# A change to a kernel

A Trainium2 kernel in raw Bass. Each change is traced through the code before it is run; then its result is given, and at the end why.

## The inputs

From the reference program:

~~~python
D_MODEL = 1024
BATCH = 1
SEQ = 1024
DEPTH = 1
DEC_BATCH = 8
DEC_SEQ = 1
PAST_LEN = 8192
PAGE_SIZE = 128
D_MIX = D_MODEL
D_CONV = D_MIX // 2
D_RET = D_MIX - D_CONV
RET_HEADS = 4
RET_HD = D_RET // RET_HEADS
CONV_WIDTH = 31
CONV_BUF = CONV_WIDTH - 1
RET_CHUNK = 128
ROPE_BASE = 10000.0
N_EXPERTS = 64
TOP_K = 6
N_GROUPS = 8
TOPK_GROUPS = 4
D_EXPERT = D_MODEL // 4
D_SHARED = D_EXPERT
ROUTED_SCALE = 2.5
MOE_BLOCK = 128
EPS = 1e-6
D_IN = 2 * D_CONV + 4 * D_RET
kernel_name = 'hybrid_conv_retention_moe_step'
F32 = jnp.float32
_drawn_inputs = setup_inputs
def setup_inputs(seed: int = 0) -> dict:
    key = jax.random.key(seed)
    ks = jax.random.split(key, 32)
    nrm = jax.random.normal
    D = D_MODEL
    return {
        'x_prompt': nrm(ks[0], (BATCH, SEQ, D), F32),
        'x_sample': nrm(ks[1], (DEC_BATCH, DEC_SEQ, D), F32),
        'c_prompt': nrm(ks[2], (BATCH, D), F32),
        'c_sample': nrm(ks[3], (DEC_BATCH, D), F32),
        'state_conv': 0.5 * nrm(ks[4], (DEPTH, DEC_BATCH, CONV_BUF, D_CONV), F32),
        'state_ret': 4.0 * nrm(ks[5], (DEPTH, DEC_BATCH, RET_HEADS, RET_HD, RET_HD), F32),
        'w_ada': 0.5 * D ** -0.5 * nrm(ks[6], (DEPTH, D, 6 * D), F32),
        'b_ada': 0.02 * nrm(ks[7], (DEPTH, 6 * D), F32),
        'g_mix': 1.0 + 0.02 * nrm(ks[8], (DEPTH, D), F32),
        'g_ffn': 1.0 + 0.02 * nrm(ks[9], (DEPTH, D), F32),
        'w_in': D ** -0.5 * nrm(ks[10], (DEPTH, D, D_IN), F32),
        'conv_w': CONV_WIDTH ** -0.5 * nrm(ks[11], (DEPTH, CONV_WIDTH, D_CONV), F32),
        'conv_b': 0.02 * nrm(ks[12], (DEPTH, D_CONV), F32),
        'conv_norm_g': 1.0 + 0.02 * nrm(ks[13], (DEPTH, D_CONV), F32),
        'conv_norm_b': 0.02 * nrm(ks[14], (DEPTH, D_CONV), F32),
        'ret_norm_g': 1.0 + 0.02 * nrm(ks[15], (DEPTH, D_RET), F32),
        'ret_norm_b': 0.02 * nrm(ks[16], (DEPTH, D_RET), F32),
        'w_out': D_MIX ** -0.5 * nrm(ks[17], (DEPTH, D_MIX, D), F32),
        'w_router': D ** -0.5 * nrm(ks[18], (DEPTH, D, N_EXPERTS), F32),
        'router_bias': 0.01 * nrm(ks[19], (DEPTH, N_EXPERTS), F32),
        'w1': D ** -0.5 * nrm(ks[20], (DEPTH, N_EXPERTS, D, D_EXPERT), F32),
        'w3': D ** -0.5 * nrm(ks[21], (DEPTH, N_EXPERTS, D, D_EXPERT), F32),
        'w2': D_EXPERT ** -0.5 * nrm(ks[22], (DEPTH, N_EXPERTS, D_EXPERT, D), F32),
        'ws1': D ** -0.5 * nrm(ks[23], (DEPTH, D, D_SHARED), F32),
        'ws3': D ** -0.5 * nrm(ks[24], (DEPTH, D, D_SHARED), F32),
        'ws2': D_SHARED ** -0.5 * nrm(ks[25], (DEPTH, D_SHARED, D), F32),
        'g_final': 1.0 + 0.02 * nrm(ks[26], (D,), F32),
    }
def setup_inputs(seed=0):
    import zlib
    import numpy as np
    out = dict(_drawn_inputs(seed))
    spreads = {}
    factors = {'g_mix': 2.864,
     'conv_norm_g': 4.073,
     'conv_norm_b': 6.124,
     'ret_norm_b': 5.031,
     'g_final': 7.669,
     'conv_b': 3.279,
     'ret_norm_g': 2.783}
    for name, (base, spread) in spreads.items():
        noise = np.random.default_rng([zlib.crc32(name.encode()), seed]).standard_normal(out[name].shape)
        drawn = base * np.exp(spread * noise) if base else spread * noise
        out[name] = __import__('jax').numpy.asarray(drawn.astype(out[name].dtype))
    for name, factor in factors.items():
        out[name] = (out[name] * factor).astype(out[name].dtype)
    return out
~~~

## The kernel

This version passes the check below. Parts that the changes do not touch are left out, as marked.

~~~python
import math
import numpy as np
import concourse.bass as bass
import concourse.mybir as mybir
from concourse.alu_op_type import AluOpType as ALU
from contextlib import ExitStack
P = 128
D = 1024
KT = D // P
SEQ, NS = 1024, 8
TP = SEQ // P
NT = TP + 1
ROWS = NT * P
DC, DR, H, HD = 512, 512, 4, 128
# ... lines 15 to 17 left out
NE, NG, PER, TOPG, TOPK = 64, 8, 8, 4, 6
# ... lines 19 to 22 left out
TOKENS = SEQ + NS
# ... lines 24 to 48 left out
QUARTERS = ()
# ... lines 50 to 53 left out
NU = len(QUARTERS) // 4
assert NU % 2 == 1 and all(len({x for x, _ in QUARTERS[4 * u:4 * u + 4]}) < 3 for u in range(NU))
TABLE = 10 * P
NOWHERE = 4 * TABLE
NX = NU
# ... lines 59 to 69 left out
LCAP = -(-(max(CAPS) + P * ROUNDS) // 32) * 32
SW = D * NS // P
WE = KT * 2 * DE + FT * D
LAST_COLS = 2 * P + NS
GROUP = 3
SHARED_AT = tuple(8 + 4 * n for n in range(NT))
# ... lines 76 to 81 left out
        self.eng, self.sem, self.base, self.k = eng, sem, 0, 0
# ... lines 83 to 85 left out
    def link(self, ins):
        self.add(ins)
        self.eng.wait_ge(self.sem, self.base + self.k)
    def at(self, base):
        self.base, self.k = base, 0
def build(nc, t, out):
    with ExitStack() as ctx:
        def sb(name, shape, dt=F32):
            return ctx.enter_context(nc.sbuf_tensor(name, shape, dt))
        def sem(name):
            return ctx.enter_context(nc.semaphore(name))
# ... lines 97 to 100 left out
        h_scaled, h_ready, x_posed, hT_ready, ub_done, ua_done, uq_done, uk_done, uv_done, ug_done, sig_ready = (
            sem(n) for n in "h_scaled h_ready x_posed hT_ready ub_done ua_done uq_done uk_done uv_done ug_done sig_ready".split())
        glu_ready, q_rot, k_rot, v_ready, sg_ready, glu_posed, win_ready, q_posed, qT_ready, k_posed, kT_ready = (
            sem(n) for n in "glu_ready q_rot k_rot v_ready sg_ready glu_posed win_ready q_posed qT_ready k_posed kT_ready".split())
        scores_done, sm_ready, kd_ready, ret_done, S_ready, conv_ready, win_shifted, sum1_done, cen_ready = (
            sem(n) for n in "scores_done sm_ready kd_ready ret_done S_ready conv_ready win_shifted sum1_done cen_ready".split())
        sq_ready, sum2_done, std_c, cnorm_ready, catA_part, gn_var, gn_std, gn_ready, ret_ready, ret_posed = (
            sem(n) for n in "sq_ready sum2_done std_c cnorm_ready catA_part gn_var gn_std gn_ready ret_ready ret_posed".split())
        catB_ready, wout_done, y_gated, x2_ready, norm2_ssq, norm2_std, x2_stored, h2_ready, h2_stored, h2_posed = (
            sem(n) for n in "catB_ready wout_done y_gated x2_ready norm2_ssq norm2_std x2_stored h2_ready h2_stored h2_posed".split())
        h2T_ready, router_done, score_ready, topk_done, cvec_in, cvec_ready, glu_last_out = (
            sem(n) for n in "h2T_ready router_done score_ready topk_done cvec_in cvec_ready glu_last_out".split())
        newconv_out, newret_out, s0_in, sconv_in, s_pe, s_act, s_dve, s_rows_stored = (
            sem(n) for n in "newconv_out newret_out s0_in sconv_in s_pe s_act s_dve s_rows_stored".split())
        h2T_stored, sh_w1_in, sh_up, sh_silu, sh_hid, sh_downs, sh_copied = (
            sem(n) for n in "h2T_stored sh_w1_in sh_up sh_silu sh_hid sh_downs sh_copied".split())
        sh_in, sh_stored = ([sem(f"{n}{g}") for g in range(2)] for n in ("sh_in", "sh_stored"))
# ... lines 118 to 120 left out
        vmask_ready, state_mm, state_upd, disp_in, pos_done, table_filled, spare_in = (
            sem(n) for n in "vmask_ready state_mm state_upd disp_in pos_done table_filled spare_in".split())
        dest_ready, slots_out, slot_in, slot_posed, slot_ready, rank_ready, rank_posed, line_ready, shw_in = (
            sem(n) for n in "dest_ready slots_out slot_in slot_posed slot_ready rank_ready rank_posed line_ready shw_in".split())
        xgT_ready, rounds_posed, h_done, silu_ready, hid_ready, hid_posed, hidT_ready, y_done, y_evac = (
            sem(n) for n in "xgT_ready rounds_posed h_done silu_ready hid_ready hid_posed hidT_ready y_done y_evac".split())
        x3_ready, fin_ssq, fin_std, dve_step, pool_step = (
            sem(n) for n in "x3_ready fin_ssq fin_std dve_step pool_step".split())
        pool_free, sp_free, x2_in, sample_in, x3s_ready, sample_ready = (
            sem(n) for n in "pool_free sp_free x2_in sample_in x3s_ready sample_ready".split())
        ada_in = [sem(f"ada_in{r}") for r in range(4)]
        win_in = [sem(f"win_in{g}") for g in range(6)]
        ring_in = [sem(f"ring_in{r}") for r in range(RING + 1)]
        acc_in = [win_in[0], win_in[1]] + [win_in[2 + i // 2] for i in range(TP - 2)]
# ... lines 135 to 148 stand in the diff
        h2T_rows = scratch("h2T_rows", ((TP - 2) * P, D))
        sh_rows_s = scratch("sh_rows_s", (NS, D))
        W = sb("W", [P, KT * 3072 + KT * D])
# ... lines 152 to 176 left out
        shw = W[:, 0:WE]
        ring = [W[:, WE * (r + 1):WE * (r + 2)] for r in (3, 1, 0, 2)] + [shw]
        assert RING == 4
# ... lines 180 to 186 stand in the diff
        odd_s = W[:, WE + TP * D + SW:WE + TP * D + 2 * SW]
        sh_s = W[:, WE + TP * D + 2 * SW:WE + TP * D + 3 * SW]
        ident = sb("ident", [P, P])
# ... lines 190 to 197 left out
        toks = sb("toks", [P, NT])
        list_val = sb("list_val", [P, TOPK, 2])
        list_row = sb("list_row", [P, 8], I32)
# ... lines 201 to 204 left out
        mods = sb("mods", [P, 5, D])
        A_m, B_m, gt_m, A_f, B_f = (mods[:, v, :] for v in range(5))
        gret = sb("gret", [P, 2, DR])
# ... lines 208 to 223 left out
        k_d = sb("k_d", [P, DR])
# ... lines 225 to 228 left out
        kT = sb("kT", [P, H, P])
        sm = sb("sm", [P, H, P])
        S = sb("S", [P, H, HD])
# ... lines 232 to 236 left out
        xr = sb("xr", [P, D])
# ... lines 238 to 257 left out
        ssq_f, std_f, rstd_f = ([tk[:, 16 * v + i:16 * v + i + 1] for i in range(NT)] for v in range(3))
        eq_k = rt2[:, 0:TOPK * NE].rearrange("p (k e) -> p k e", k=TOPK)
        U = [ctx.enter_context(nc.psum_tensor(f"U{i}", [P, 512], F32)) for i in range(2)]
        X = ctx.enter_context(nc.psum_tensor("X", [P, D], F32))
        T0 = ctx.enter_context(nc.psum_tensor("T0", [P, 512], F32))
        R = ctx.enter_context(nc.psum_tensor("R", [P, D], F32))
        R2 = ctx.enter_context(nc.psum_tensor("R2", [P, 512], F32))
        Xk = X[:, :].rearrange("p (k n) -> p k n", k=KT)
        T4 = T0[:, :].rearrange("p (h n) -> p h n", h=4)
        inner, cross = (R[:, 512 * i:512 * i + 512].rearrange("p (h n) -> p h n", h=H) for i in range(2))
        Us = U[0][:, 256:512]
        logits_s = Us[0:NS, 0:NE]
        R24 = R2[:, :].rearrange("p (h n) -> p h n", h=4)
        Rk = R[:, :].rearrange("p (k n) -> p k n", k=KT)
        sh_h2T = [W[:, WE + GROUP * D * g:WE + GROUP * D * (g + 1)].rearrange("p (t k n) -> p t k n", t=GROUP, k=KT) for g in range(2)]
        flat_qT, flat_S, flat_o, flat_win = (x[:, :, :].rearrange("p h n -> p (h n)") for x in (qT, S, o_t, win))
        sh_hidT = ((flat_qT, flat_S), (flat_o, flat_win), (sig, rt2))
# ... lines 275 to 281 stand in the diff
        hsil, hid = sg[:, 0:DE], sg[:, DE:2 * DE]
        hidT = glu[:, 0:DE].rearrange("p (f n) -> p f n", f=FT)
# ... lines 284 to 291 left out
        lists = k_d[:, 0:128].rearrange("p (c j a) -> p c j a", c=2, a=2)
        more, more_tok = k_d[:, 128:130], k_d[:, 132:140].rearrange("p (q a) -> p q a", q=4)
        disp = cv[:, :, :].rearrange("p c n -> p (c n)")
# ... lines 295 to 308 stand in the diff
        ORDER = (GB, GA, GV, GQ, GG, GK)
        ADA_AT = {(0, GQ): (8,), (0, GG): (9, 10), (0, GK): (11, 12, 13, 14), (1, GB): (15, 16, 17, 18), (1, GA): (19, 20, 21, 22, 23)}
        BANK = {GB: 0, GA: 1, GV: 0, GQ: 1, GG: 0, GK: 1}
        def floor(n):
            return max(n, 0) if isinstance(n, int) else n
        def scores_of(m):
            if isinstance(m, int):
                return sc_2[:, m % 2, :]
            return sc_2[:, bass.ds((m + 4) % 2, 1), :].rearrange("p a e -> p (a e)")
# ... lines 318 to 321 left out
        def in_pieces(rows):
            return rows.rearrange("b (c n) -> (b c) n", n=SW)
        def sh_width(g):
            return LAST_COLS if g == 2 else GROUP * P
        def sh_pair(g, f):
            return sh_pairs[f if g > 0 else 0]
        def sh_rows(n):
            return NS if n == TP else P
        block = ctx.enter_context(nc.Block())
        @block.sync
        def _(sp):
# ... lines 333 to 345 left out
            sp.dma_start(ident[:, :], t["ident"]).then_inc(c_in, 16)
            for p in range(4):
                load_ada(p)
            for j in range(4):
                cols = slice(256 * j, 256 * j + 256)
                rows = t["b_ada"].rearrange("a (v n) -> a v n", v=6)[0:1, :, cols]
                sp.dma_start(ada_bias[32 * j:32 * j + 32], rows.to_broadcast([32, 6, 256])).then_inc(bada_in, 16)
# ... lines 353 to 365 left out
            for o, n in ((mean_w, "mean_w"), (maskT, "maskT"), (rows_c, "rows_c"), (lt, "lt"), (tri, "tri"), (counts, "list_base"),
                         (toks, "toks"), (dcol, "dcol")):
# ... lines 368 to 370 left out
            def load_next(i):
# ... lines 372 to 374 left out
                else:
                    sp.dma_start(x_t[:, :], t["x_prompt"][0][bass.ds((i + 1) * P, P), :]).then_inc(x_in, 16)
            def load_rope(i):
                sp.wait_ge(k_rot, i + 1)
# ... lines 379 to 385 stand in the diff
                if isinstance(j, int) and j == 0:
                    sp.wait_ge(start_act, 2)
# ... lines 388 to 390 left out
                sp.dma_start(xr[:, :], t["x_prompt"][0][bass.ds(j * P, P), :]).then_inc(xr_in, 16)
# ... lines 392 to 406 left out
            for v, m in ((2, 2), (3, 4), (4, 3)):
                sp.dma_start(mods[:, v, :], everywhere(mod_rows[0:1, D * m:D * m + D])).then_inc(modv_in, 16)
            sp.dma_start(gret[:, 0, :], everywhere(t["ret_norm_g"][0:1, :])).then_inc(modv_in, 16)
            sp.dma_start(gret[:, 1, :], everywhere(t["ret_norm_b"][0:1, :])).then_inc(modv_in, 16)
            sp.dma_start(w_out[:, :, :], t["w_out"][0].rearrange("(k p) n -> p k n", p=P)).then_inc(wout_in, 16)
            sp.dma_start(list_tab.rearrange("(b r) a -> b (r a)", b=NE), t["list_pad"].rearrange("(b r) a -> b (r a)", b=NE)).then_inc(table_filled, 16)
            load_residual(0)
            load_rope(1)
# ... lines 415 to 422 stand in the diff
                load_residual(i - 1)
                store_h2T(i - 2)
                load_rope(i)
            sp.wait_ge(h_ready, TP)
            sp.dma_start(mods[0:NS, 0, :], mod_rows[1:9, D:2 * D]).then_inc(smod_in, 16)
            sp.dma_start(mods[0:NS, 1, :], mod_rows[1:9, 0:D]).then_inc(smod_in, 16)
# ... lines 429 to 437 left out
            def pieces(rows):
                return [(slice(32 * j, 32 * j + NS), rows[:, QW * j:QW * j + QW]) for j in range(4)]
            def load_shared(x, name, done):
                sp.dma_start(shw[:, KT * DE * x:KT * DE * (x + 1)].rearrange("p (k n) -> p k n", k=KT),
                             t[name][0].rearrange("(k p) n -> p k n", p=P)).then_inc(done, 16)
            def load_group(g):
                sp.wait_ge(h2T_stored, 16 * (TP - 2))
                for x in range(GROUP):
                    at = (GROUP * g + x) * P
                    sp.dma_start(sh_h2T[g][:, x, :, :].rearrange("p k n -> p (k n)"), h2T_rows[at:at + P, :]).then_inc(sh_in[g], 16)
# ... lines 448 to 451 left out
            sp.dma_start(own_row, t["own_row"]).then_inc(sconv_in, 16)
            sp.dma_start(gret_s, t["ret_norm_rows"]).then_inc(sconv_in, 16)
# ... lines 454 to 460 stand in the diff
            sp.wait_ge(h2_ready, TP - 1)
            sp.dma_start(h2_rows[(TP - 2) * P:(TP - 1) * P, :], xr[:, :]).then_inc(h2_stored, 16)
            for o, m in ((gates_s, 2), (As, 4), (Bs, 3)):
                for rows, piece in pieces(mod_rows[1:9, D * m:D * m + D]):
                    sp.dma_start(o[rows, :], piece).then_inc(smod_in, 16)
            load_group(1)
            load_residual(TP - 1)
            def load_up(e, r, x):
                sp.dma_start(ring[r][:, KT * DE * x:KT * DE * (x + 1)], t[("w1", "w3")[x]][0][bass.ds(e, 1)].rearrange(
                    "a (p k) n -> p (a k n)", p=P)).then_inc(ring_in[r], 16)
            def load_down(e, r):
                sp.dma_start(ring[r][:, KT * 2 * DE:],
                             t["w2"][0][bass.ds(e, 1)].rearrange("a (p f) n -> p (a f n)", p=P)).then_inc(ring_in[r], 16)
# ... lines 474 to 477 left out
            sp.wait_ge(x_posed, NT)
            sp.dma_start(gt_f, everywhere(mod_rows[0:1, 5 * D:6 * D])).then_inc(x2_in, 16)
            sp.wait_ge(s_dve, S_GLU)
            for c in range(CT):
                sp.dma_start(out["new_conv_sample"][0][:, CW - 2, P * c:P * c + P], glu_s[32 * c:32 * c + NS, :]).then_inc(newconv_out, 16)
# ... lines 483 to 489 stand in the diff
                sp.dma_start(piece, h2_s[rows, :]).then_inc(s_rows_stored, 16)
            sp.wait_ge(catA_part, 4 * TP)
# ... lines 492 to 498 left out
            sp.wait_ge(x2_stored, 16 * TP)
# ... lines 500 to 514 left out
            sp.wait_ge(slots_out, 16 * TOPK * NT)
# ... lines 516 to 524 left out
            for s in range(4, NE):
                if s == SLOT.index(RING):
# ... lines 527 to 529 left out
            with sp.Fori(0, ROUNDS) as rd:
                with sp.If(rd < rounds):
                    with sp.Fori(0, NE) as s:
                        b = rd * NE + s
                        sp.wait_ge(scattered[1], 16 * ODD)
                        sp.wait_ge(scattered[0], 16 * EVEN + 16 * b)
                        sp.sem_inc(sp_free, 1)
                        sp.wait_ge(y_done, NX + b)
                        sp.sem_inc(sp_free, 1)
                        e = sp.value_load(line_i[0:1, bass.ds(s, 1)], min_val=0, max_val=NE - 1)
                        c = sp.value_load(caps_i[0:1, bass.ds(s, 1)], min_val=0, max_val=max(CAPS))
                        rows = list_tab[bass.ds(e * LCAP + c + rd * P, P), :]
                        sp.dma_start(more, rows).then_inc(more_in, 16)
                        for i in range(4):
                            sp.dma_start(more_tok[32 * i:32 * i + 32], rows.rearrange("(q t) a -> t q a", q=4)).then_inc(more_in, 16)
# ... lines 545 to 556 stand in the diff
                sp.dma_start(g_s[rows], t["g_final"].rearrange("(c n) -> c n", n=SW)).then_inc(sample_in, 16)
            sp.wait_ge(scattered[0], 16 * EVEN + 16 * NE * rounds)
            sp.sem_inc(sp_free, 1)
            sp.wait_ge(scattered[1], 16 * ODD)
            sp.dma_start(acc_s, in_pieces(acc_rows[SEQ:TOKENS, :])).then_inc(sample_in, 16)
            sp.dma_start(odd_s, in_pieces(acc_rows[TABLE + SEQ:TABLE + TOKENS, :])).then_inc(sample_in, 16)
            sp.dma_start(sh_s, in_pieces(sh_rows_s)).then_inc(sample_in, 16)
            for i in range(TP):
                sp.dma_start(acc_t[i], acc_rows[P * i:P * i + P, :]).then_inc(acc_in[i], 16)
                sp.dma_start(odd_t[i], acc_rows[TABLE + P * i:TABLE + P * i + P, :]).then_inc(acc_in[i], 16)
            for i in range(TP):
                sp.wait_ge(fin_ready, i + 1)
                sp.dma_start(out["y_prompt"][0][P * i:P * i + P, :], acc_t[i]).then_inc(fin_stored, 16)
            sp.wait_ge(sample_ready, 1)
            sp.dma_start(in_pieces(out["y_sample"][:, 0, :]), acc_s).then_inc(fin_stored, 16)
            sp.wait_ge(fin_stored, 16 * NT)
# ... lines 573 to 575 left out
        def _(pe):
            mm, tr = nc.tensor.matmul, nc.tensor.transpose
# ... lines 578 to 635 left out
            def state_product(n):
                half, h = n // H, n % H
                rows = slice(32 * h, 32 * h + NS)
# ... lines 639 to 641 left out
            def sh_up_part(g, f, x, first=0, past=KT):
# ... lines 643 to 647 left out
                for k in range(first, past):
                    at = KT * DE * x + DE * k + P * f
                    rows = last_h2T[:, k, :] if g == 2 else sh_h2T[g][:, :, k, :]
# ... lines 651 to 653 left out
            def sh_down(n):
                g, at, rows = min(n // GROUP, 2), P * (n % GROUP), sh_rows(n)
# ... lines 656 to 956 left out
            for x in range(1, NX):
                await_weights(x)
                up(x, parts_of(x), x % 2)
                if x in SHARED_AT:
                    sh_down(SHARED_AT.index(x))
                down(x - 1, parts_of(x - 1))
                hidden_trans(x)
                if x == 3:
                    pe.wait_ge(rounds_posed, 1)
                    mm(U[0][0:1, 0:NE], rounds_c[0:NE, :], ident[0:NE, 0:NE], start=True, stop=True).then_inc(rounds_posed, 1)
            down(NX - 1, parts_of(NX - 1))
# ... lines 968 to 970 left out
            with pe.Fori(0, ROUNDS) as rd:
                with pe.If(rd < rounds):
                    with pe.Fori(0, NE) as s:
                        b = rd * NE + s
                        pe.wait_ge(ring_in[0], 48 * SLOT.count(0) + 48 + 48 * b)
                        up(NX + b, ring_0, 0)
# ... lines 977 to 992 stand in the diff
            nc.scalar.activation(xr[0:9, :], xr[0:9, :], ACT.Silu).then_inc(start_act, 1)
            act.wait_ge(start_act, 1)
            act.wait_ge(start_pe, 1)
            act.wait_ge(state_zero, 1)
            nc.scalar.activation(cT[:, :, 0:9], X[:, 0:16 * KT].rearrange("p (k n) -> p k n", k=KT)[:, :, 0:9],
# ... lines 998 to 1011 left out
            def norm2(m, n, squares=junk2):
                act.wait_ge(x2_ready, m + 1)
                act.wait_ge(k_rot, n)
                nc.scalar.activation(squares, xr[:, :], ACT.Square, accum_out=ssq2).then_inc(norm2_ssq, 1)
# ... lines 1016 to 1093 left out
            nc.scalar.activation(A_m, X[:, :], ACT.Copy).then_inc(start_act, 1)
            act.wait_ge(start_pe, 3)
            for c in range(2):
                nc.scalar.activation(B_m[:, 512 * c:512 * c + 512], U[c][:, :], ACT.Copy).then_inc(start_act, 1)
# ... lines 1098 to 1109 left out
            nc.scalar.activation(sig_s, U[0][:, 128:256], ACT.Sigmoid).then_inc(s_act, 1)
            nc.scalar.activation(v_s, U[1][:, 0:128], ACT.Copy)
            nc.scalar.activation(sg_s, U[1][:, 128:256], ACT.Silu).then_inc(s_act, 1)
            retention_part(T4, k_posed, TP, kT[:, :, :], kT_ready)
            retention_part(U[1][:, 384:512], s_pe, S_POSED, qT_s, s_act)
            def sh_silu_part(g, f):
# ... lines 1116 to 1126 stand in the diff
            act.wait_ge(s_dve, S_GN_VAR)
            nc.scalar.activation(gstd_s, mv_s[:, 1:2], ACT.Sqrt, bias=eps_c[:, 0:1]).then_inc(s_act, 1)
            act.wait_ge(gn_var, TP)
# ... lines 1130 to 1136 left out
            retention_part(T0[:, 0:128].rearrange("p (h b) -> p h b", h=H)[:, :, 0:NS], s_pe, S_RET_POSED, cat_s[:, CT:, 0:NS], s_act)
# ... lines 1138 to 1146 left out
            nc.scalar.activation(T0[:, P:2 * P], T0[:, 0:P], ACT.Sqrt, bias=eps_c[:, 0:1]).then_inc(std_c, 1)
# ... lines 1148 to 1159 left out
            norm2(TP - 1, TP, junk)
            h2T_copy(TP - 1, last_h2T[:, :, P:2 * P], Rk)
            score(TP - 1)
# ... lines 1163 to 1171 stand in the diff
                nc.scalar.activation(hsil, U[1][:, 0:DE], ACT.Silu).then_inc(silu_ready, 1)
# ... lines 1173 to 1184 stand in the diff
                with act.If(rd < rounds):
                    with act.Fori(0, NE) as s:
                        blk_silu(rd * NE + s + NX)
            def last_sum(i, x, ready, n):
                act.wait_ge(ready, n)
                nc.scalar.activation(junk[:, 0:x.shape[1]], x, ACT.Square, accum_out=ssq_f[i]).then_inc(fin_ssq, 1)
# ... lines 1191 to 1194 left out
            act.wait_ge(fin_ssq, 1)
            for i in range(TP):
                last_sum(i, acc_t[i], x3_ready, i + 1)
                act.wait_ge(fin_ssq, i + 2)
                last_norm(i, ssq_f[i])
            act.wait_ge(rows_summed, 17)
            last_norm(TP, T0[:, 0:1])
        @block.vector
        def _(dve):
# ... lines 1204 to 1220 left out
            def ada_vector(x):
# ... lines 1222 to 1225 left out
                ins = v.tensor_tensor(o, R[:, 512 * (x % 2):512 * (x % 2) + 256], ada_bias[:, VECTOR[x], :], ALU.add)
                if VECTOR[x] in (1, 4):
                    link(ins)
                    ins = v.scalar_tensor_tensor(o, o, 1.0, ada_gain[:, VECTOR[x] // 4, :], ALU.add, ALU.mult)
# ... lines 1230 to 1240 left out
            def rotate(o, bank, done, i):
# ... lines 1242 to 1244 left out
                half = [P, H, HD // 2]
# ... lines 1246 to 1251 left out
            def conv(first, last):
                ins = None
                for w in range(first, last):
                    for c in range(CT):
                        if w == 0:
                            ins = v.tensor_scalar(cv[:, c, :], win[:, c, 0:P], cw[:, c, 0:1], cvec[:, c:c + 1], ALU.mult, ALU.add)
                        else:
                            dve.wait_ge(dve_step, own.base + conv_step[c])
                            ins = v.scalar_tensor_tensor(cv[:, c, :], win[:, c, w:w + P], cw[:, c, w:w + 1], cv[:, c, :],
# ... lines 1261 to 1283 left out
            def groups_kept(m, scores):
# ... lines 1285 to 1291 left out
                for g in range(NG):
                    ins = v.max(top8s[:, PER * g:PER * g + PER], sel[:, PER * g:PER * g + PER])
# ... lines 1294 to 1344 left out
            def body(i, front=True, tail=True, route=True, nxt=True, lag=True, late=True):
# ... lines 1346 to 1372 left out
                if tail:
# ... lines 1374 to 1384 left out
                    for h in range(H):
                        ins = v.scalar_tensor_tensor(S[:, h, :], S[:, h, :], float(GAMMA[h] ** P), R24[:, h, :], ALU.mult, ALU.add)
                    link(ins)
                    ins = v.tensor_tensor(o_t[:, :, :], o_t[:, :, :], inner, ALU.add)
                    ins.then_inc(S_ready, 1)
                    dve.wait_ge(S_ready, j + 1)
                if tail:
                    for h in range(H):
                        ins = v.bn_stats(bn[:, h, :], o_t[:, h, :])
                    link(ins)
                    v.memset(scrap[:, :], 0.0)
                    for h in range(H):
                        ins = v.bn_aggr(mv[:, h, :], bn[:, h, :])
# ... lines 1398 to 1404 left out
                if tail:
                    dve.wait_ge(gn_std, j + 1)
                    link(v.reciprocal(gstd[:, :], gstd[:, :]))
                    for h in range(H):
                        ins = v.tensor_scalar(o_t[:, h, :], o_t[:, h, :], mv[:, h, 0:1], gstd[:, h:h + 1], ALU.subtract, ALU.mult)
# ... lines 1410 to 1450 left out
            def sample_rows():
# ... lines 1452 to 1456 left out
                half = [P, 2, HD // 2]
# ... lines 1458 to 1475 left out
            def sample_cross():
                dve.wait_ge(s_pe, S_CROSS)
                for half in range(2):
                    ins = v.tensor_tensor(cross_all[:, 4 * half:4 * half + 4], U[half][:, :].rearrange("p (b e) -> p b e", b=4),
# ... lines 1480 to 1517 left out
            def sh_hid_part(g, f):
                dve.wait_ge(sh_up, 4 * g + 2 * f + 2)
# ... lines 1520 to 1536 stand in the diff
                s0 = S0[:, 4 * half:4 * half + 4, h, :]
                v.scalar_tensor_tensor(s0, s0, float(GAMMA[h]), R[:, 512 * (n % 2):512 * (n % 2) + 512].rearrange("p (b e) -> p b e", b=4),
                                       ALU.mult, ALU.add).then_inc(state_upd, 1)
            def transposed(n, z, r):
                dve.wait_ge(h_done, floor(n - 1))
# ... lines 1542 to 1546 left out
            def blk_hid(n):
                dve.wait_ge(silu_ready, n + 1)
                v.tensor_tensor(hid, U[1][:, DE:2 * DE], hsil, ALU.mult).then_inc(hid_ready, 1)
# ... lines 1550 to 1569 stand in the diff
            sample_rows()
            link(v.memset(sc_s, 0.5))
            place(TP - 4, pick, TP - 1)
# ... lines 1573 to 1576 left out
            v.tensor_tensor(k_d[:, :].rearrange("p (h d) -> p h d", h=H), k_r[:, :].rearrange("p (h d) -> p h d", h=H),
# ... lines 1578 to 1585 left out
            for h in range(H):
                ins = v.scalar_tensor_tensor(S[:, h, :], S[:, h, :], float(GAMMA[h] ** P), R24[:, h, :], ALU.mult, ALU.add)
            link(ins)
            v.tensor_tensor(o_t[:, :, :], o_t[:, :, :], inner, ALU.add).then_inc(S_ready, 1)
            dve.wait_ge(S_ready, TP)
            for h in range(H):
                ins = v.bn_stats(bn[:, h, :], o_t[:, h, :])
            link(ins)
            v.memset(scrap[:, :], 0.0)
            for h in range(H):
                ins = v.bn_aggr(mv[:, h, :], bn[:, h, :])
            ins.then_inc(gn_var, 1)
# ... lines 1598 to 1601 left out
            for h in range(H):
                ins = v.tensor_scalar(o_t[:, h, :], o_t[:, h, :], mv[:, h, 0:1], gstd[:, h:h + 1], ALU.subtract, ALU.mult)
# ... lines 1604 to 1642 left out
            link(v.tensor_reduce(rank_c[0:NE, :], diag[0:NE, :], AX.X, ALU.add))
# ... lines 1644 to 1649 left out
            v.tensor_copy(line_i, U[0][0:1, 64:128])
            link(v.tensor_tensor(quarter_row, U[0][:, 0:2], quarter_no, ALU.add))
# ... lines 1652 to 1656 left out
            sh_hid_part(2, 0)
            dve.wait_ge(slot_posed, 1)
            for c in range(2):
# ... lines 1660 to 1665 stand in the diff
            sh_hid_part(2, 1)
            link(v.tensor_tensor(diag[0:NE, :], cnt[0:NE, :], own_e, ALU.mult))
            link(v.tensor_reduce(cnt_c[0:NE, :], diag[0:NE, :], AX.X, ALU.add))
            link(v.tensor_tensor(diag[0:NE, :], in_line[0:NE, :], cap_of[0:NE, :], ALU.mult))
            link(v.tensor_reduce(cap_c[0:NE, :], diag[0:NE, :], AX.X, ALU.add))
            link(v.tensor_tensor(over_c[0:NE, :], cnt_c[0:NE, :], cap_c[0:NE, :], ALU.subtract))
# ... lines 1672 to 1677 stand in the diff
            blk_hid(1)
# ... lines 1679 to 1684 stand in the diff
            link(v.tensor_reduce(rounds_f, U[0][0:1, 0:NE], AX.X, ALU.max))
            v.tensor_copy(rounds_i, rounds_f).then_inc(rounds_known, 1)
            for x in range(4, NX):
                block(x)
            blk_y(NX - 1)
            dve.wait_ge(rounds_known, 1)
            rounds = dve.value_load(rounds_i, min_val=0, max_val=ROUNDS)
            with dve.Fori(0, ROUNDS) as rd:
                with dve.If(rd < rounds):
                    with dve.Fori(0, NE) as s:
                        b = rd * NE + s
# ... lines 1696 to 1728 stand in the diff
            dve.wait_ge(fin_std, NT)
            link(v.reciprocal(rstd_f[TP], std_f[TP]))
            v.scalar_tensor_tensor(acc_s, acc_s, rstd_f[TP], g_s, ALU.mult, ALU.mult).then_inc(sample_ready, 1)
        @block.gpsimd
        def _(pool):
# ... lines 1734 to 1738 left out
            def ret_out(j):
                o = o_t[:, :, :].rearrange("p h e -> p (h e)")
                pool.wait_ge(gn_ready, j + 1)
                own.link(g_.tensor_tensor(o, o, gret[:, 0, :], ALU.mult))
                own.link(g_.tensor_tensor(o, o, gret[:, 1, :], ALU.add))
                pool.wait_ge(sg_ready, j + 1)
                g_.tensor_tensor(o, o, sg[:, :], ALU.mult).then_inc(ret_ready, 1)
            def fill_list(m, rows=P):
                pool.wait_ge(dest_ready, m + 1)
                pool.sem_inc(pool_free, 1)
                for k in range(TOPK):
                    pool.indirect_dma_start(list_tab, bass.IndirectOffsetOnAxis(ap=list_row[0:rows, k:k + 1], axis=0),
                                            list_val[0:rows, k, :], None, bounds_check=NE * LCAP - 1,
                                            oob_is_err=False).then_inc(slots_out, 16)
# ... lines 1753 to 1775 left out
            def gather(x):
                pool.wait_ge(xgT_ready, floor(x - 1))
# ... lines 1778 to 1782 left out
                for q in range(4):
                    pool.indirect_dma_start(xgs[x % 2][:, QW * q:QW * q + QW], None, h2_quarters,
                                            bass.IndirectOffsetOnAxis(ap=at[:, q, :], axis=0),
                                            bounds_check=4 * TOKENS - 1, oob_is_err=False).then_inc(gathered[x % 2], 16)
            def scatter(x):
                at = slot_i[:, x:x + 1]
                pool.wait_ge(y_evac, x + 1)
                if x > 0:
                    pool.wait_ge(scattered[1 - x % 2], 16 * ((x + 1) // 2))
# ... lines 1792 to 1797 stand in the diff
            fill_list(TP)
            pool.wait_ge(line_ready, 1)
            pool.wait_ge(slots_out, 16 * TOPK * NT)
            for c in range(2):
                pool.indirect_dma_start(lists[:, c, :, :].rearrange("p j a -> p (j a)"), None, list_q,
                                        bass.IndirectOffsetOnAxis(ap=quarter_i[:, c:c + 1], axis=0),
                                        bounds_check=NE * LCAP // 32 - 1, oob_is_err=False).then_inc(slot_in, 16)
            pool.wait_ge(slot_ready, 1)
            pool.wait_ge(h2_stored, 16 * TP)
# ... lines 1807 to 1816 stand in the diff
            with pool.Fori(0, ROUNDS) as rd:
                with pool.If(rd < rounds):
                    with pool.Fori(0, NE) as s:
# ... lines 1820 to 1822 left out
                        for q in range(4):
                            pool.indirect_dma_start(xgs[0][:, QW * q:QW * q + QW], None, h2_quarters,
                                                    bass.IndirectOffsetOnAxis(ap=tok_cur[:, 0, q:q + 1], axis=0),
                                                    bounds_check=4 * TOKENS - 1, oob_is_err=False).then_inc(gathered[0], 16)
                        pool.wait_ge(y_evac, NX + b + 1)
                        pool.sem_inc(pool_free, 1)
                        pool.indirect_dma_start(acc_rows, bass.IndirectOffsetOnAxis(ap=slot_cur, axis=0), y_sbs[0], None,
                                                bounds_check=2 * TABLE - 1, oob_is_err=False,
                                                compute_op=ALU.add).then_inc(scattered[0], 16)
GAMMA = [1.0 - 2.0 ** (-5.0 - h) for h in range(H)]
# ... lines 1833 to 1835 left out
def constants():
# ... lines 1837 to 1845 left out
    rows = np.concatenate([gam[None, :] ** (i[:, None] + 1) * HD ** -0.5, gam[None, :] ** (P - 1 - i[:, None]),
# ... lines 1847 to 1853 left out
    return {
# ... lines 1855 to 1857 left out
        "rows_c": rows, "lt": np.tile((g[None, :] < g[:, None])[None], (P, 1, 1)),
# ... lines 1859 to 1888 left out
~~~

## The check

Each version is built for the chip and then run in the instruction-level simulator with its race detector on. The run must end, and the outputs must be finite and agree with the reference within bounds. A version can fail by a data race, a semaphore race, a deadlock, NaN or inf, wrong values, a read of memory that it has not written, or a refusal by the build. The simulator fills memory that was never written with NaN and refuses most reads of bytes that still belong to an earlier tile.

## Change 1, to the kernel above

~~~diff
--- before.py
+++ after.py
@@ -135,14 +135,14 @@
         acc_there = [16 + 32, 16 + 32] + [16 + 64] * (TP - 2)
         rows_summed = win_in[5]
         assert TP == 8
-        sum_done, gated = sem("sum_done"), sem("gated")
+        gate_ready, sh_s_stored = sem("gate_ready"), sem("sh_s_stored")
         fin_ready, fin_stored = sem("fin_ready"), sem("fin_stored")
         more_in, more_ready, rounds_known = sem("more_in"), sem("more_ready"), sem("rounds_known")
         gathered, scattered = ([sem(f"{n}{r}") for r in range(2)] for n in ("gathered", "scattered"))
         def scratch(name, shape, dt=F32):
             return nc.dram_tensor(name, shape, dt, kind="Internal").ap()
         mod_rows = scratch("mod_rows", (1 + NS, 6 * D))
-        x2_rows = scratch("x2_rows", (TOKENS, D))
+        x2_rows_s = scratch("x2_rows_s", (NS, D))
         h2_rows = scratch("h2_rows", (TOKENS, D))
         acc_rows = scratch("acc_rows", (2 * TABLE, D))
         list_tab = scratch("list_tab", (NE * LCAP, 2))
@@ -180,7 +180,6 @@
         QW = D // 4
         h2_quarters = h2_rows.rearrange("t (i c) -> (t i) c", i=4)
         xg_b, y_sb_b = (W[:, (RING + 1) * WE + D * i:(RING + 1) * WE + D * i + D] for i in range(2))
-        x2_t = [shw[:, D * i:D * i + D] for i in range(6)]
         acc_t = [W[:, WE + D * i:WE + D * i + D] for i in range(TP)]
         acc_s = W[:, WE + TP * D:WE + TP * D + SW]
         odd_t = [W[:, WE + (TP + 1 + i) * D:WE + (TP + 1 + i) * D + D] for i in range(TP)]
@@ -275,7 +274,7 @@
         sh_sil = glu
         xgT, y_sb = (cat, hT), xr
         xgs, y_sbs = (xg_b, x_t[:, :]), (y_sb[:, :], y_sb_b)
-        sh_x2 = (gt_m, gret[:, :, :].rearrange("p v n -> p (v n)"))
+        sh_y = (gt_m, gret[:, :, :].rearrange("p v n -> p (v n)"))
         sh_w2 = mods[:, 3:5, :]
         sh_pairs = ((X[:, 0:512], X[:, 512:1024]), (U[1], T0))
         sh_free = (0, 1, 2, 0, 3, 4)
@@ -295,14 +294,15 @@
         key_low, quarter_of, rank_of, cap_of, list_base = (disp[:, a:b] for a, b in ((0, 64), (64, 320), (320, 384), (384, 448), (448, 512)))
         slot_i = kT[:, 0, 0:64].bitcast(I32)
         slot_w = kT[:, 1, 0:64]
+        gate_on, gate_off = kT[:, 2, 0:NU], kT[:, 3, 0:NU]
+        more_on, more_off = k_d[:, 152:153], k_d[:, 153:154]
         slot_base = k_d[:, 192:192 + NU]
         tok_qb = q_r[:, 0:256].bitcast(I32).rearrange("p (q b) -> p q b", q=4)
         e_row, quarter_no, steps = dcol[:, 0:1], dcol[:, 1:3], dcol[:, 3:3 + ROUNDS]
         list_q = list_tab.rearrange("(r j) a -> r (j a)", j=32)
         blk_no, quart = rows_c[:, 9:10], rows_c[:, 10:11]
         pos_m, cnt_m = R2[:, 0:NE], R2[:, NE:2 * NE]
-        gt_f, g_fin = mods[:, 0, :], mods[:, 1, :]
-        x2_t += [mods[:, 2, :], mods[:, 3, :]]
+        gt_f, gate_t, g_fin = mods[:, 0, :], mods[:, 1, :], mods[:, 3, :]
         x2_s, gt_s, g_s = (gret[:, 0, SW * x:SW * x + SW] for x in range(3))
         same_row = maskT[:, 0, :]
         VECTOR = (1, 0, 2, 3, 4, 5)
@@ -379,7 +379,7 @@
                 sp.dma_start(rope[:, :, :], t["rope"][bass.ds((i + 1) * P, P)]).then_inc(rope_in, 16)
             def store_route(m):
                 sp.wait_ge(x2_ready, m + 1)
-                sp.dma_start(x2_rows[bass.ds(m * P, P), :], xr[:, :]).then_inc(x2_stored, 16)
+                sp.dma_start(acc_rows[bass.ds(m * P, P), :], xr[:, :]).then_inc(x2_stored, 16)
                 sp.wait_ge(h2_ready, m + 1)
                 sp.dma_start(h2_rows[bass.ds(m * P, P), :], xr[:, :]).then_inc(h2_stored, 16)
             def load_residual(j):
@@ -415,8 +415,8 @@
             def store_h2T(m):
                 sp.wait_ge(h2T_ready, m + 1)
                 sp.dma_start(h2T_rows[bass.ds(m * P, P), :], cat[:, :, :].rearrange("p k n -> p (k n)")).then_inc(h2T_stored, 16)
+            sp.dma_start(acc_rows[SEQ:TABLE, :], t["zeros"]).then_inc(spare_in, 16)
             with sp.Fori(2, TP - 1) as i:
-                sp.dma_start(acc_rows[bass.ds(i * 2 * P - 4 * P, 2 * P), :], t["zeros"]).then_inc(spare_in, 16)
                 sp.dma_start(acc_rows[bass.ds(i * 2 * P + TABLE - 4 * P, 2 * P), :], t["zeros"]).then_inc(spare_in, 16)
                 load_next(i)
                 store_route(i - 2)
@@ -454,7 +454,7 @@
             for b in range(NS):
                 sp.dma_start(S0[:, b], t["state_ret"][0][b].rearrange("h d e -> d h e")).then_inc(s0_in, 16)
             sp.wait_ge(x2_ready, TP - 1)
-            sp.dma_start(x2_rows[(TP - 2) * P:(TP - 1) * P, :], xr[:, :]).then_inc(x2_stored, 16)
+            sp.dma_start(acc_rows[(TP - 2) * P:(TP - 1) * P, :], xr[:, :]).then_inc(x2_stored, 16)
             load_shared(1, "ws3", shw_in)
             sp.dma_start(same_b, t["same_b"]).then_inc(smod_in, 16)
             sp.dma_start(xs, t["x_sample_rows"]).then_inc(smod_in, 16)
@@ -483,7 +483,7 @@
             sp.wait_ge(S_ready, TP)
             sp.dma_start(out["new_ret_prompt"][0, 0].rearrange("h d e -> d h e"), S[:, :, :]).then_inc(newret_out, 16)
             sp.wait_ge(s_dve, S_X2)
-            for rows, piece in pieces(x2_rows[SEQ:TOKENS, :]):
+            for rows, piece in pieces(x2_rows_s):
                 sp.dma_start(piece, xs[rows, :]).then_inc(s_rows_stored, 16)
             sp.wait_ge(s_dve, S_H2)
             for rows, piece in pieces(h2_rows[SEQ:TOKENS, :]):
@@ -545,12 +545,11 @@
                         load_expert(e, 0)
             sp.wait_ge(x2_in, 16)
             for n in range(2):
-                sp.wait_ge(sh_stored[n], 16 * ((NT + 1 - n) // 2))
+                sp.wait_ge(sh_stored[n], 16 * (TP // 2))
+            sp.wait_ge(sh_s_stored, 16)
             sp.dma_start(g_fin, everywhere(t["g_final"].rearrange("(a n) -> a n", a=1))).then_inc(x2_in, 16)
-            for i in range(TP):
-                sp.dma_start(x2_t[i], x2_rows[P * i:P * i + P, :]).then_inc(x2_in, 16)
             sp.dma_start(same_row, t["same_row"]).then_inc(sample_in, 16)
-            sp.dma_start(x2_s, in_pieces(x2_rows[SEQ:TOKENS, :])).then_inc(sample_in, 16)
+            sp.dma_start(x2_s, in_pieces(x2_rows_s)).then_inc(sample_in, 16)
             for b in range(NS):
                 rows = slice(b * P // NS, (b + 1) * P // NS)
                 sp.dma_start(gt_s[rows], in_pieces(mod_rows[1 + b:2 + b, 5 * D:6 * D])).then_inc(sample_in, 16)
@@ -977,16 +976,8 @@
                         hidden_trans(NX + b)
                         down(NX + b, ring_0)
             pe.wait_ge(y_evac, NX)
-            for i in range(1, TP):
-                pe.wait_ge(acc_in[i], acc_there[i])
-                pe.wait_ge(gated, floor(i - 1))
-                for half in (slice(0, 512), slice(512, 1024)):
-                    for x in (acc_t[i], odd_t[i]):
-                        last = mm((X, R)[i % 2][:, half], ident[:, :], x[:, half], start=x is acc_t[i], stop=x is odd_t[i])
-                last.then_inc(sum_done, 1)
-                if i == 1:
-                    pe.wait_ge(fin_ssq, 1)
-                    mm(T0[:, 0:1], same_row, ssq_f[TP], start=True, stop=True).then_inc(rows_summed, 1)
+            pe.wait_ge(fin_ssq, 1)
+            mm(T0[:, 0:1], same_row, ssq_f[TP], start=True, stop=True).then_inc(rows_summed, 1)
         @block.scalar
         def _(act):
             act.wait_ge(c_in, 48)
@@ -1116,11 +1107,6 @@
                 act.wait_ge(sh_up, 4 * g + 2 * f + 1)
                 act.wait_ge(sh_hid, 2 * g + f)
                 nc.scalar.activation(sh_sil[:, 0:sh_width(g)], sh_pair(g, f)[0][:, 0:sh_width(g)], ACT.Silu).then_inc(sh_silu, 1)
-            def load_x2(n):
-                act.dma_start(sh_x2[n % 2], x2_rows[P * n:P * n + P, :]).then_inc(sh_in[n % 2], 16)
-            def store_shared(n):
-                act.wait_ge(sh_copied, n + 1)
-                act.dma_start(x2_rows[P * n:P * n + P, :] if n < TP else sh_rows_s, sh_x2[n % 2][0:sh_rows(n), :]).then_inc(sh_stored[n % 2], 16)
             norm2(TP - 2, TP)
             act.wait_ge(glu_last_out, 16)
             sh_silu_part(0, 0)
@@ -1163,9 +1149,6 @@
             for g in (1, 2):
                 sh_silu_part(g, 0)
                 sh_silu_part(g, 1)
-            act.wait_ge(x2_stored, 16 * TP)
-            for n in range(2):
-                load_x2(n)
             def blk_silu(n):
                 act.wait_ge(h_done, n + 1)
                 act.wait_ge(hid_ready, n)
@@ -1173,12 +1156,9 @@
             blk_silu(0)
             for x in range(1, NX):
                 blk_silu(x)
-                if x - 1 in SHARED_AT:
-                    store_shared(SHARED_AT.index(x - 1))
-                if x - 3 in SHARED_AT and SHARED_AT.index(x - 3) + 2 < TP:
-                    n = SHARED_AT.index(x - 3)
-                    act.wait_ge(sh_stored[n % 2], 16 * (n // 2 + 1))
-                    load_x2(n + 2)
+                if x - 1 == SHARED_AT[TP]:
+                    act.wait_ge(sh_copied, NT)
+                    act.dma_start(sh_rows_s, sh_y[TP % 2][0:NS, :]).then_inc(sh_s_stored, 16)
             act.wait_ge(rounds_known, 1)
             rounds = act.value_load(rounds_i, min_val=0, max_val=ROUNDS)
             with act.Fori(0, ROUNDS) as rd:
@@ -1520,17 +1500,14 @@
                 dve.wait_ge(sh_silu, 2 * g + f + 1)
                 w = sh_width(g)
                 v.tensor_tensor(sh_hidT[g][f][:, 0:w], sh_sil[:, 0:w], sh_pair(g, f)[1][:, 0:w], ALU.mult).then_inc(sh_hid, 1)
-            def sh_add(n):
+            def sh_out(n):
                 dve.wait_ge(sh_downs, n + 1)
+                if n > 1:
+                    dve.wait_ge(sh_stored[n % 2], 16 * (n // 2))
                 if n == TP:
-                    dve.wait_ge(sh_stored[n % 2], 16 * (n // 2))
-                    v.tensor_copy(sh_x2[n % 2][0:NS, :], X[0:NS, :]).then_inc(sh_copied, 1)
-                    return
-                if n == 0:
-                    dve.wait_ge(x2_in, 16)
-                link(v.tensor_tensor(X[:, :], X[:, :], gt_f, ALU.mult))
-                dve.wait_ge(sh_in[n % 2], 16 * GROUP + 16 * (n // 2 + 1))
-                v.tensor_tensor(sh_x2[n % 2], X[:, :], sh_x2[n % 2], ALU.add).then_inc(sh_copied, 1)
+                    v.tensor_copy(sh_y[n % 2][0:NS, :], X[0:NS, :]).then_inc(sh_copied, 1)
+                else:
+                    v.tensor_tensor(sh_y[n % 2], X[:, :], gt_f, ALU.mult).then_inc(sh_copied, 1)
             def state_update(n):
                 half, h = n // H, n % H
                 dve.wait_ge(state_mm, n + 1)
@@ -1550,20 +1527,26 @@
             def blk_hidT(n):
                 dve.wait_ge(hid_posed, n + 1)
                 v.tensor_copy(hidT, T0[:, 0:DE].rearrange("p (f n) -> p f n", f=FT)).then_inc(hidT_ready, 1)
+            def gate(x):
+                if x > 0:
+                    dve.wait_ge(y_evac, x)
+                v.tensor_scalar(gate_t, gt_f, gate_on[:, x:x + 1], gate_off[:, x:x + 1], ALU.mult, ALU.add).then_inc(gate_ready, 1)
             def blk_y(x):
                 dve.wait_ge(y_done, x + 1)
+                dve.wait_ge(gate_ready, x + 1)
                 dve.wait_ge(scattered[x % 2], 16 * (x // 2))
                 if x == 0:
                     dve.wait_ge(h2_stored, 16 * TP)
-                v.tensor_scalar(y_sbs[x % 2], R[:, :], slot_w[:, x:x + 1], None, ALU.mult).then_inc(y_evac, 1)
+                v.scalar_tensor_tensor(y_sbs[x % 2], R[:, :], slot_w[:, x:x + 1], gate_t, ALU.mult, ALU.mult).then_inc(y_evac, 1)
             def block(x):
                 blk_hid(x)
                 blk_y(x - 1)
                 blk_hidT(x)
                 if x in SHARED_AT:
-                    sh_add(SHARED_AT.index(x))
+                    sh_out(SHARED_AT.index(x))
                 if x + 2 < NX:
                     xpose(x + 2)
+                gate(x)
             dve.wait_ge(win_ready, TP)
             dve.wait_ge(catA_part, 4 * (TP - 1))
             conv(0, 16)
@@ -1660,6 +1643,9 @@
                 v.tensor_scalar(tok_qb[:, :, 32 * c:32 * c + 32], U[0][:, P * c:P * c + P].rearrange("p (q u) -> p q u", q=4),
                                 quart[:, 0:1], 4.0, ALU.add, ALU.mult)
             v.tensor_copy(slot_w, U[0][:, 320:384])
+            v.tensor_scalar(gate_on, U[0][:, 256:256 + NU], float(SEQ), None, ALU.is_lt)
+            v.tensor_scalar(gate_off, U[0][:, 256:256 + NU], float(SEQ), None, ALU.is_ge)
+            v.tensor_scalar(list_row[:, 0:TP], toks[:, 0:TP], float(TABLE), None, ALU.add)
             v.tensor_tensor(slot_i[:, 0:NU], U[0][:, 256:256 + NU], slot_base, ALU.add).then_inc(slot_ready, 1)
             dve.wait_ge(slot_ready, 1)
             xpose(0)
@@ -1672,6 +1658,8 @@
             link(v.tensor_scalar(over[0:NE, :], steps[0:NE, :], over_c[0:NE, :], None, ALU.is_lt))
             v.tensor_reduce(rounds_c[0:NE, :], over[0:NE, :], AX.X, ALU.add).then_inc(rounds_posed, 1)
             xpose(1)
+            dve.wait_ge(x2_in, 16)
+            gate(0)
             blk_hid(0)
             blk_hidT(0)
             xpose(2)
@@ -1679,6 +1667,7 @@
             blk_y(0)
             blk_hidT(1)
             xpose(3)
+            gate(1)
             block(2)
             block(3)
             dve.wait_ge(rounds_posed, 2)
@@ -1696,33 +1685,31 @@
                         dve.wait_ge(more_in, 80 * b + 80)
                         v.tensor_scalar(tok_cur[:, 0, :], more_tok[:, :, 0], quart[:, 0:1], 4.0, ALU.add, ALU.mult)
                         v.tensor_copy(slot_cur, more[:, 0:1]).then_inc(more_ready, 1)
+                        v.tensor_scalar(more_on, more[:, 0:1], float(SEQ), None, ALU.is_lt)
+                        v.tensor_scalar(more_off, more[:, 0:1], float(SEQ), None, ALU.is_ge).then_inc(gate_ready, 1)
+                        dve.wait_ge(gate_ready, NX + 2 * b + 1)
+                        dve.wait_ge(y_evac, NX + b)
+                        v.tensor_scalar(gate_t, gt_f, more_on, more_off, ALU.mult, ALU.add).then_inc(gate_ready, 1)
                         dve.wait_ge(gathered[0], 64 * EVEN + 64 * b + 64)
                         transposed(NX + b, 0, 0)
                         blk_hid(NX + b)
                         blk_hidT(NX + b)
                         dve.wait_ge(y_done, NX + b + 1)
-                        v.tensor_scalar(y_sbs[0], R[:, :], more[:, 1:2], None, ALU.mult).then_inc(y_evac, 1)
+                        dve.wait_ge(gate_ready, NX + 2 * b + 2)
+                        v.scalar_tensor_tensor(y_sbs[0], R[:, :], more[:, 1:2], gate_t, ALU.mult, ALU.mult).then_inc(y_evac, 1)
             def finish(i):
                 dve.wait_ge(fin_std, i + 1)
                 link(v.reciprocal(rstd_f[i], std_f[i]))
                 v.scalar_tensor_tensor(acc_t[i], acc_t[i], rstd_f[i], g_fin, ALU.mult, ALU.mult).then_inc(fin_ready, 1)
-            dve.wait_ge(x2_in, 16 * (TP + 2))
+            dve.wait_ge(x2_in, 32)
             dve.wait_ge(sample_in, 16 * 21)
             link(v.tensor_tensor(acc_s, acc_s, odd_s, ALU.add))
             link(v.tensor_tensor(acc_s, acc_s, sh_s, ALU.add))
             link(v.tensor_tensor(acc_s, acc_s, gt_s, ALU.mult))
             v.tensor_tensor(acc_s, acc_s, x2_s, ALU.add).then_inc(x3s_ready, 1)
             for i in range(TP):
-                if i == 0:
-                    dve.wait_ge(acc_in[i], acc_there[i])
-                    link(v.tensor_tensor(acc_t[i], acc_t[i], odd_t[i], ALU.add))
-                    ins = v.tensor_tensor(acc_t[i], acc_t[i], gt_f, ALU.mult)
-                else:
-                    dve.wait_ge(sum_done, i)
-                    ins = v.tensor_tensor(acc_t[i], (X, R)[i % 2][:, :], gt_f, ALU.mult)
-                ins.then_inc(gated, 1)
-                dve.wait_ge(gated, i + 1)
-                v.tensor_tensor(acc_t[i], acc_t[i], x2_t[i], ALU.add).then_inc(x3_ready, 1)
+                dve.wait_ge(acc_in[i], acc_there[i])
+                v.tensor_tensor(acc_t[i], acc_t[i], odd_t[i], ALU.add).then_inc(x3_ready, 1)
                 if i > 0:
                     finish(i - 1)
             finish(TP - 1)
@@ -1792,6 +1779,13 @@
                 pool.indirect_dma_start(acc_rows, bass.IndirectOffsetOnAxis(ap=at, axis=0), y_sbs[x % 2], None,
                                         bounds_check=2 * TABLE - 1, oob_is_err=False,
                                         compute_op=ALU.add).then_inc(scattered[x % 2], 16)
+            def scatter_shared(n, x):
+                pool.wait_ge(sh_copied, n + 1)
+                pool.wait_ge(scattered[1 - x % 2], 16 * ((x + 1) // 2))
+                pool.indirect_dma_start(acc_rows, bass.IndirectOffsetOnAxis(ap=list_row[:, n:n + 1], axis=0), sh_y[n % 2], None,
+                                        bounds_check=2 * TABLE - 1, oob_is_err=False,
+                                        compute_op=ALU.add).then_inc(sh_stored[n % 2], 16)
+                pool.wait_ge(sh_stored[n % 2], 16 * (n // 2 + 1))
             fill_list(TP - 3)
             fill_list(TP - 2)
             fill_list(TP - 1, NS)
@@ -1807,10 +1801,13 @@
             pool.wait_ge(s_rows_stored, 128)
             for x in range(3):
                 gather(x)
-            pool.wait_ge(spare_in, 16 * 10)
+            pool.wait_ge(spare_in, 16 * 6)
+            pool.wait_ge(x2_stored, 16 * TP)
             for x in range(NX):
                 if x + 3 < NX:
                     gather(x + 3)
+                if x in SHARED_AT[0:TP]:
+                    scatter_shared(SHARED_AT.index(x), x)
                 scatter(x)
             pool.wait_ge(rounds_known, 1)
             rounds = pool.value_load(rounds_i, min_val=0, max_val=ROUNDS)
~~~

### Trace

1. Hunks in order.
 - Semaphores: `sum_done, gated` become `gate_ready, sh_s_stored`; DRAM `x2_rows` becomes `x2_rows_s` (NS, D).
 - Aliases: `x2_t` goes. `sh_x2` is renamed `sh_y` (gt_m, gret). New: `gate_on/off` in kT rows 2 and 3, `more_on/off` in k_d[152:154], `gate_t` = mods[:,1]. `g_fin` moves to mods[:,3].
 - SP: x2 tiles go to `acc_rows`, with one zero DMA for SEQ:TABLE and five for the second table. The sample x2 has its own tensor, and the final x2 loads go.
 - PE: the final sums go; the `same_row` matmul stays.
 - ACT: `load_x2` and `store_shared` go; one sample store stays.
 - DVE: `sh_out`, `gate`, gated `blk_y`, gate tables, `list_row` rewritten, gating in the rounds loop, shorter finish.
 - Pool: `scatter_shared`; waits on spare_in 96 and x2_stored 16*TP.

2. Arithmetic. Before, a prompt row was x2 + gt*shared + gt*(even + odd). Now the even table starts at x2, each routed row is scaled by weight*gt before the scatter, and gt*shared is accumulated into the odd table. `acc_t + odd_t` is the same sum. For tokens at or above SEQ the gate is gt*0 + 1 = 1; the sample tail still multiplies by `gt_s` and adds `sh_s` and `x2_s`. The sample rows of both tables must therefore start at zero.

3. Initialisation. `acc_rows[SEQ:TABLE, :]` is rows 1024 to 1279, that is 256 rows, the 2*P shape that `t["zeros"]` filled before. The loop runs i=2..6, with starts 1280, 1536, up to 2304, each 256 rows, so 1280..2559 is covered. Increments: 1+5 = 6, matching `spare_in, 16 * 6`. Rows 0..1023 get x2 from `store_route` for tiles 0..4 and the explicit TP-2 store. The stores for TP-3 and TP-1 are in left-out lines, and `x2_stored, 16 * TP` counts eight in all. Pool waits for spare_in and x2_stored before its first accumulate, which closes the order of plain write and accumulate.

4. Can two accumulates meet on one row? SHARED_AT is 8, 12, ..., 40, all even. `scatter_shared(0, 8)` targets token + TABLE, the odd table. Its wait is scattered[1] >= 16*((9)//2) = 64, which is blocks 1, 3, 5, 7: every odd scatter issued so far. It then waits `sh_stored[0] >= 16` before `scatter(8)`, and block 9 is later on the queue. At x=36, n=7: scattered[1] >= 16*18, and sh_stored[1] >= 16*(3+1) = 64. The Trainium skill says an accumulate must wait for the earlier DMA's semaphore; both sides do. Indices within one DMA are 128 separate tokens if `toks` holds P*m+p.

5. Does `toks` column n mean prompt tile n? `fill_list(TP - 1, NS)` comes before `fill_list(TP)`, so routing order puts the sample tile eighth. If `toks` were in routing order, column 7 would hold sample tokens and tile 7's shared output would go astray. The table's definition and `place` are left out, so order and tile may be distinct. The printed lines show no fault here, but it stays a residual risk.

6. `list_row` reuse. It is [P, 8] int32 and `list_row[:, 0:TP]` fills it exactly. Its last readers are the `fill_list` scatters. Pool waits `slots_out, 16 * TOPK * NT` before the gathers that raise `slot_in`, which feeds the transposes behind `slot_posed`; DVE waits slot_posed before this write. The write precedes the `slot_i` instruction on DVE, whose `slot_ready` Pool waits on. Closed in both directions.

7. Gate tables. They read U[0][:, 256:256+NU] ahead of `slot_i`, which reads the same columns, so the bank is held until slot_ready. `is_lt` and `is_ge` against 1024.0 are exact. The DVE read after the write is fenced by `dve.wait_ge(slot_ready, 1)` on a later instruction of the same in-order engine. The kT rows 2 and 3 are not used in the printed lines after `kT` itself; `slot_i` and `slot_w` occupy rows 0 and 1.

8. `gate_t` in mods[:,1], formerly B_m and the sample modulation. Are its readers finished? The gt_f load waits `x_posed, NT`, so all nine normalised tiles were formed and transposed; DVE waits `x2_in, 16` before `gate(0)`. x2_in at that moment can hold only gt_f, since `g_fin` comes after `sp.wait_ge(x2_in, 16)`. Can the earlier wait deadlock? SP issues gt_f after the last residual load, ahead of its waits on s_dve and slots_out, so nothing at DVE's slot stage is needed by it.

9. Gate counts. gate(0), gate(1), then block(2..NX-1) give NX increments. `blk_y(0)` needs 1; block(2) calls `blk_y(1)`, which needs 2 and has gate(1) ahead of it. A middle trip: block(20) runs blk_y(19), needing gate_ready 20 from gate(19), then gate(20) waits y_evac 20, just raised by blk_y(19). The final `blk_y(NX-1)` needs NX. In the rounds, b=0 waits NX+1 and NX+2, b=1 waits NX+3 and NX+4, with two increments per block. `gate_t` is overwritten only after y_evac NX+b. No cycle and no early wait.

10. Rounds operands. `more_on` reads `more` after more_in; SP refills `more` only after scattered[0] for the prior block, which follows y_evac and hence these reads. Whether k_d[152:154] meets `tok_cur` or `slot_cur` is in left-out lines. `blk_y` has one PSUM tensor, R, with `gate_t` in SBUF and a pointer scalar: the skill allows one PSUM tensor input.

11. `sh_out`. n=0 and n=1 need no buffer wait; gt_m and gret had their last prompt readers before x2 and h2 of all tiles, and `blk_y(0)` waited h2_stored 16*TP. n=2 waits sh_stored[0] >= 16; n=8 waits 64 = four scatters (0, 2, 4, 6). Does Pool stall against DVE? At x=8 Pool waits sh_copied 1 from block(8); that needs blk_y(7), which needs scattered[1] >= 48, already past. xpose(10) uses a gather issued by Pool at x=7. Then block(9) runs blk_y(8), needing scattered[0] >= 64, blocks 0, 2, 4, 6. No cycle.

12. Sample store. ACT at x=41 waits `sh_copied, NT`, raised in block(40), which does not need ACT's later work. `sh_y[TP % 2]` is sh_y[0], the buffer `sh_out(8)` wrote. SP then waits 64 on each sh_stored and 16 on sh_s_stored.

13. Final loads. `g_fin` in mods[:,3] overlays `sh_w2`; sh_s_stored implies sh_copied 9 and all nine sh_downs, so PE has finished with it. `x2_s` goes into gret, whose last scatter is covered by sh_stored[1]. Its DRAM source was stored under s_rows_stored, which Pool waited before the gathers and before any sh_stored. x2_in ends at 32; sample_in is 1+1+8+8+3 = 21 DMAs, as awaited.

14. Tail. The removed PE loop waited acc_in; DVE now waits acc_there for every tile. x3_ready rises once per tile, ACT sums it, and finish(i-1) waits fin_std i. The `same_row` matmul waits fin_ssq 1, which follows x3s_ready after all DVE reads of T0. `rows_summed` remains 17. No remaining wait on `sum_done` or `gated` is printed.

15. Weighing: the riskiest access is the shared accumulate into the odd table, closed by its scattered[1] wait and its own sh_stored wait before the next scatter. The `toks` column order and hidden aliases remain unseen. No printed line yields a fault, so the forecast is a pass.

Verdict before the run: it passes the check (chance of passing: 80 in 100).

### Result

The version passed the check.

## Why change 1 passed

A near version failed with a data race:

~~~text
RaceCondition: Single-core race (core 0)
WRITE(mods) without proper synchronization with prior op READ(mods) which is DVE instruction #1813, but this WRITE is only synchronized with DVE instructions through #1812.
Prior Instruction I-9424 : DVE TensorScalarPtr wait:S[h2_stored]>=128 out=[dt.float32@xr_set:[[1024, 128], [1, 1024]]] in=[dt.float32@R_set:[[1024, 128], [1, 1024]], dt.float32@kT_set+128:[[512, 128], [1, 1]], dt.float32@mods_set+1024:[[5120, 128], [1, 1024]]] op0=AluOpType.mult reverse0=False op1=AluOpType.mult reverse1=False apply_transpose=False is_tensor_scalar_addr=False is_scalar_tensor_tensor=True is_tensor_tensor_scan=False negate_second_output=False  update:S[y_evac]++1
[cut]
~~~

From that version to this one:

~~~diff
--- before.py
+++ after.py
@@ -136,5 +136,5 @@
         rows_summed = win_in[5]
         assert TP == 8
-        gate_ready = sem("gate_ready")
+        gate_ready, sh_s_stored = sem("gate_ready"), sem("sh_s_stored")
         fin_ready, fin_stored = sem("fin_ready"), sem("fin_stored")
         more_in, more_ready, rounds_known = sem("more_in"), sem("more_ready"), sem("rounds_known")
@@ -546,5 +546,6 @@
             sp.wait_ge(x2_in, 16)
             for n in range(2):
-                sp.wait_ge(sh_stored[n], 16 * ((NT + 1 - n) // 2))
+                sp.wait_ge(sh_stored[n], 16 * (TP // 2))
+            sp.wait_ge(sh_s_stored, 16)
             sp.dma_start(g_fin, everywhere(t["g_final"].rearrange("(a n) -> a n", a=1))).then_inc(x2_in, 16)
             sp.dma_start(same_row, t["same_row"]).then_inc(sample_in, 16)
@@ -1158,5 +1159,5 @@
                 if x - 1 == SHARED_AT[TP]:
                     act.wait_ge(sh_copied, NT)
-                    act.dma_start(sh_rows_s, sh_y[TP % 2][0:NS, :]).then_inc(sh_stored[TP % 2], 16)
+                    act.dma_start(sh_rows_s, sh_y[TP % 2][0:NS, :]).then_inc(sh_s_stored, 16)
             act.wait_ge(rounds_known, 1)
             rounds = act.value_load(rounds_i, min_val=0, max_val=ROUNDS)
@@ -1528,4 +1529,6 @@
                 v.tensor_copy(hidT, T0[:, 0:DE].rearrange("p (f n) -> p f n", f=FT)).then_inc(hidT_ready, 1)
             def gate(x):
+                if x > 0:
+                    dve.wait_ge(y_evac, x)
                 v.tensor_scalar(gate_t, gt_f, gate_on[:, x:x + 1], gate_off[:, x:x + 1], ALU.mult, ALU.add).then_inc(gate_ready, 1)
             def blk_y(x):
@@ -1686,4 +1689,5 @@
                         v.tensor_scalar(more_off, more[:, 0:1], float(SEQ), None, ALU.is_ge).then_inc(gate_ready, 1)
                         dve.wait_ge(gate_ready, NX + 2 * b + 1)
+                        dve.wait_ge(y_evac, NX + b)
                         v.tensor_scalar(gate_t, gt_f, more_on, more_off, ALU.mult, ALU.add).then_inc(gate_ready, 1)
                         dve.wait_ge(gathered[0], 64 * EVEN + 64 * b + 64)
~~~

The place most easily broken is `gate_t`: a single buffer, `mods[:, 1, :]`, that `blk_y` reads as its second tensor and `gate` rewrites for the next block, both on DVE. The order on the queue puts `blk_y(x - 1)` before `gate(x)`, but the checker wants the earlier read finished by a semaphore wait. `if x > 0: dve.wait_ge(y_evac, x)` supplies it, since `blk_y(x - 1)` raises `y_evac` to x on completion; in the rounds `dve.wait_ge(y_evac, NX + b)` does the same.

The near version lacks both waits. Its message names a WRITE of mods against the READ by I-9424, whose operands are `R`, a column of `kT_set` and `mods_set+1024`, with `wait:S[h2_stored]>=128` and an increment of `y_evac`. That is `blk_y(0)`, the only call that waits `h2_stored` at 16*8 = 128. The writer is cut from the message; likely it is `gate(1)`, the next write of `gate_t` on DVE.

The deciding rule, that same-engine order on DVE does not clear a write after a read, comes from the message. The near version also put the sample store on `sh_stored[TP % 2]`; the passing version moves it to `sh_s_stored`. Its run, stopped by the first race, shows nothing about that.

On a chip. No chip run of this version is shown, and a pass in the simulator leaves that open.

The trace in hindsight. Step 9 decided it: "`gate_t` is overwritten only after y_evac NX+b", with the block(20) trip showing the same wait.

Step 11: "gt_m and gret had their last prompt readers before x2 and h2 of all tiles" stands only partly on the printed lines: `ret_out` reads `gret` for the prompt tiles, and the sample's rows are loaded into `gret_s`, whose place is not printed and which the step does not claim to cover.

Step 7's "fenced by `dve.wait_ge(slot_ready, 1)`" rests on a wait for a later DVE instruction covering the earlier ones; the near message counts in that way ("through #1812").

Steps 3, 5, 8 and 10 rested partly on left-out lines. The pass settles `toks` order in the simulator.

To carry over. When a change adds a single buffer that one DVE instruction reads and a later DVE instruction rewrites, look for a wait on the completion increment of the reader or of a later DVE instruction, or an explicit drain, before the rewrite; queue order alone was refused here.
